# A change to a kernel

A Trainium2 kernel in Tile. Each change is traced through the code before it is run; then its result is given, and at the end why.

## The inputs

From the reference program:

~~~python
D_MODEL = 1024
BATCH = 1
SEQ = 512
DEPTH = 2
GRID_W = 64
CTX_LEN = 256
N_AB_LAYERS = (DEPTH + 1) // 2
N_SSD_LAYERS = DEPTH // 2
HGRN_HEADS = 4
HGRN_DK = 128
HGRN_DV = 128
HGRN_WIDTH = HGRN_HEADS * HGRN_DK
GLA_CHUNK = 32
NA_HEADS = 8
NA_DH = 64
NA_WIDTH = NA_HEADS * NA_DH
NA_KR = 8
NA_KC = 16
NA_QCB = 16
NA_NCB = GRID_W // NA_QCB
NA_BAND_W = NA_QCB + NA_KC
AB_IN = 5 * HGRN_WIDTH + 3 * NA_WIDTH
AB_MIX = HGRN_HEADS * HGRN_DV + NA_WIDTH
SSD_INNER = 2 * D_MODEL
SSD_HEADDIM = 64
SSD_HEADS = SSD_INNER // SSD_HEADDIM
SSD_GROUPS = 8
SSD_HPG = SSD_HEADS // SSD_GROUPS
SSD_STATE = 128
SSD_CONV = 5
SSD_CHUNK = 64
SSD_CONV_DIM = SSD_INNER + 2 * SSD_GROUPS * SSD_STATE
SSD_IN = SSD_INNER + SSD_CONV_DIM + 2 * SSD_HEADS
N_EXPERTS = 16
EXPERT_FF = 1024
CAPACITY_FACTOR = 2
RMS_EPS = 1e-6
NEG_INF = -1e30
F32 = jnp.float32
kernel_name = 'hybrid_hgrn2_natten_ssd_ecmoe_dit'
_drawn_inputs = setup_inputs
def setup_inputs(seed: int = 0) -> dict:
    key = jax.random.key(seed)
    ks = iter(jax.random.split(key, 32))
    D = D_MODEL
    def nrm(shape, s):
        return jax.random.normal(next(ks), shape, F32) * s
    u_dt = jax.random.uniform(next(ks), (N_SSD_LAYERS, 2, SSD_HEADS), F32)
    dt0 = jnp.exp(u_dt * (math.log(0.1) - math.log(1e-3)) + math.log(1e-3))
    a_init = jax.random.uniform(next(ks), (N_SSD_LAYERS, 2, SSD_HEADS), F32, 1.0, 16.0)
    return {
        'x': nrm((BATCH, SEQ, D), 1.0),
        'c': nrm((BATCH, D), 1.0),
        'ctx': nrm((BATCH, CTX_LEN, D), 1.0),
        'c_ctx': nrm((D,), 1.0),
        'ada_w': nrm((DEPTH, D, 6 * D), 0.5 * D ** -0.5),
        'ada_b': nrm((DEPTH, 6 * D), 0.02),
        'norm_g': 1.0 + nrm((DEPTH, 2, D), 0.02),
        'final_g': 1.0 + nrm((D,), 0.02),
        'ab_w_in': nrm((N_AB_LAYERS, D, AB_IN), D ** -0.5),
        'ab_w_out': nrm((N_AB_LAYERS, AB_MIX, D), AB_MIX ** -0.5),
        'hgrn_lb_logits': nrm((2, N_AB_LAYERS + 1, HGRN_WIDTH), 0.1),
        'hgrn_onorm_g': 1.0 + nrm((N_AB_LAYERS, HGRN_DV), 0.02),
        'na_rpb': nrm((N_AB_LAYERS, NA_HEADS, 2 * NA_KR - 1, 2 * NA_KC - 1), 0.1),
        'ssd_w_in': nrm((N_SSD_LAYERS, D, SSD_IN), D ** -0.5),
        'ssd_conv_w': nrm((N_SSD_LAYERS, SSD_CONV, SSD_CONV_DIM), SSD_CONV ** -0.5),
        'ssd_conv_b': nrm((N_SSD_LAYERS, SSD_CONV_DIM), 0.02),
        'ssd_a_log': jnp.log(a_init),
        'ssd_dt_bias': dt0 + jnp.log(-jnp.expm1(-dt0)),
        'ssd_d': 1.0 + nrm((N_SSD_LAYERS, SSD_HEADS), 0.1),
        'ssd_norm_g': 1.0 + nrm((N_SSD_LAYERS, SSD_INNER), 0.02),
        'ssd_w_out': nrm((N_SSD_LAYERS, SSD_INNER, D), SSD_INNER ** -0.5),
        'moe_router': nrm((DEPTH, D, N_EXPERTS), D ** -0.5),
        'moe_w1': nrm((DEPTH, N_EXPERTS, D, EXPERT_FF), D ** -0.5),
        'moe_w3': nrm((DEPTH, N_EXPERTS, D, EXPERT_FF), D ** -0.5),
        'moe_w2': nrm((DEPTH, N_EXPERTS, EXPERT_FF, D), EXPERT_FF ** -0.5),
    }
def setup_inputs(seed=0):
    import zlib
    import numpy as np
    out = dict(_drawn_inputs(seed))
    spreads = {}
    factors = {'norm_g': 4.77,
     'final_g': 7.937,
     'hgrn_lb_logits': 8.0,
     'hgrn_onorm_g': 8.0,
     'na_rpb': 8.0,
     'ssd_conv_b': 24.44,
     'ssd_d': 38.952,
     'ssd_norm_g': 46.498}
    for name, (base, spread) in spreads.items():
        noise = np.random.default_rng([zlib.crc32(name.encode()), seed]).standard_normal(out[name].shape)
        drawn = base * np.exp(spread * noise) if base else spread * noise
        out[name] = jnp.asarray(drawn.astype(out[name].dtype))
    for name, factor in factors.items():
        out[name] = (out[name] * factor).astype(out[name].dtype)
    return out
~~~

## The kernel

This version passes the check below. Parts that the changes do not touch are left out, as marked.

~~~python
from contextlib import ExitStack
import numpy as np
import concourse.bass as bass
import concourse.tile as tile
from concourse import mybir
from concourse.masks import make_identity
from concourse._compat import with_exitstack
F32 = mybir.dt.float32
F32R = mybir.dt.float32r
I32 = mybir.dt.int32
U32 = mybir.dt.uint32
AF = mybir.ActivationFunctionType
ALU = mybir.AluOpType
AX = mybir.AxisListType
PSUM = bass.MemoryType.PSUM
DRAM = bass.MemoryType.DRAM
D = 1024
KT = 8
LAT = 512
CTX = 256
TOK = LAT + CTX
NTL = LAT // 128
NTC = CTX // 128
NT = NTL + NTC
EPS = 1e-6
WP = 2
NEXP = 16
VEC_ROWS = {}
# ... lines 29 to 34 left out
FC = 640
W1, W2 = ((None, None, None, None, None, None, 2, 0), (0, 0, 0, 4, 4, 4, 4, 4)), 8
NAD, NH, NE, NL = (0, 0, 0, 0, 0, 1, 1, 1), 4, 6, 4
NVEC = -(-(_r + 64) // 128) * 128
@with_exitstack
def kernel_body(ctx: ExitStack, tc: tile.TileContext, A: dict, out: bass.AP):
    nc = tc.nc
    V, S, G, T, SY = nc.vector, nc.scalar, nc.gpsimd, nc.tensor, nc.sync
    const = ctx.enter_context(tc.tile_pool(name="const", bufs=1))
    wpool = ctx.enter_context(tc.tile_pool(name="wpool", bufs=WP))
    ps = ctx.enter_context(tc.tile_pool(name="ps", bufs=1, space=PSUM))
    dram = ctx.enter_context(tc.tile_pool(name="dram", bufs=1, space=DRAM))
    def bank(tag, bufs, shape=None, name=None):
        return ps.tile(shape or [128, 512], F32, tag=tag, bufs=bufs, name=name or tag)
    def o_bank(shape=None):
        return bank("o", 1, shape)
    def mm_bank(shape=None):
        return bank("mm", 3, shape)
    def tp_bank(shape=None):
        return bank("tp", 2, shape)
    def at_bank(shape=None):
        return bank("at", 2, shape)
    def mm(o, l, r, start, stop, **k):
        return T.matmul(o, l, r, start=start, stop=stop, skip_group_check=True, **k)
    ident = const.tile([128, 128], F32, name="ident")
    make_identity(nc, ident)
    def tr(o, i):
        k, b = i.shape[0], i.base_partition()
        if o.base_partition():
            return mm(o, i, ident[b:b + k, b:b + k], True, True)
        else:
            return T.transpose(o, i, ident[b:b + k, b:b + k])
    vecT = const.tile([128, NVEC], F32, name="vecT")
    with tc.tile_pool(name="vload", bufs=1) as vl:
        v = vl.tile([128, NVEC // 128, 128], F32, name="vrow")
# ... lines 70 to 74 left out
    def vec(n, i0=0, cnt=None):
        r, c = VEC_ROWS[n]
        return vecT[:, r + i0: r + (i0 + cnt if cnt is not None else c)]
    sT = const.tile([128, KT, 32], F32, name="sT")
# ... lines 79 to 82 left out
    def clear(p):
        n = p.shape[-1] * (p.shape[-2] if len(p.shape) > 2 else 1)
        o = p if len(p.shape) > 2 else p.rearrange("p (a b) -> p a b", b=128)
        mm(o, zero, zero.unsqueeze(1).to_broadcast([128, n // 128, 128]), True, False)
    def warm(n, after=None):
        p = bank("o", 1, [128, 512], "warm")
        if after is not None:
            if after.dtype == F32:
                mm(p[:64, :after.shape[-1]], vecT[:after.shape[0], NVEC - 64:], after, True, True)
            else:
                r = after.bitcast(mybir.dt.bfloat16)
                mm(p[:64, :r.shape[-1]], zero[:r.shape[0], :64], r, True, True)
        for _ in range(n):
            mm(p.rearrange("p (a b) -> p a b", b=128), zero, zero.unsqueeze(1).to_broadcast([128, 4, 128]), True, True)
    negh = const.tile([128, 8], F32, name="negh")
    G.memset(negh, -0.5)
    sm = ctx.enter_context(tc.tile_pool(name="sm", bufs=2))
    def rsqrt(ms, n, scale, pool=sm, parts=128):
        t = pool.tile([128, n], F32, tag="rs_t", name="rs_t")[:parts]
        y = pool.tile([128, n], F32, tag="rs_y", name="rs_y")[:parts]
        z = pool.tile([128, n], F32, tag="rs_z", name="rs_z")[:parts]
        V.tensor_scalar(t, ms, scale, EPS, op0=ALU.mult, op1=ALU.add)
        G.tensor_tensor(y, t, negh[:parts, :n], ALU.pow)
        V.tensor_tensor(z, y, y, ALU.mult)
        V.tensor_tensor(z, z, t, ALU.mult)
        V.tensor_scalar(z, z, -0.5, 1.5, op0=ALU.mult, op1=ALU.add)
        V.tensor_tensor(y, y, z, ALU.mult)
        return y
    modT = [const.tile([128, 48, 2], F32, name=f"modT{l}") for l in range(2)]
    sel = const.tile([128, 2, 2], F32, name="sel")
    i4 = ident.rearrange("p (t r q) -> p t r q", t=2, r=2)
    V.tensor_tensor(sel, i4[:, :, 0, :2], i4[:, :, 1, :2], ALU.add)
    sel4 = const.tile([128, NEXP], F32, name="sel4")
# ... lines 116 to 118 left out
    def ada_unit(l, u, pool, w=None, bank=tp_bank, eng=None):
        p = bank([128, 128])
        if w is None:
            w = pool.tile([128, KT, 256], F32, tag="w", name="w_ada")
# ... lines 123 to 127 left out
        row = sm.tile([128, 128], F32, name="ada_row", bufs=1)
# ... lines 129 to 139 left out
    def more_ada(n, pool=wpool, bank=tp_bank):
        for _ in range(min(n, len(ada_left))):
            ada_unit(*ada_left.pop(0), pool, bank=bank)
    AB = {}
    def mod_tiles(l, n):
        a = const.tile([128, 8, 2], F32, tag=f"A{n}", name=f"A{l}{n}")
        AB[l, n] = (a, modT[l][:, 3 * n * 8:(3 * n + 1) * 8, :])
        return AB[l, n]
    def mod_part(l, n, k0, k1):
        V.scalar_tensor_tensor(AB[l, n][0][:, k0:k1, :], modT[l][:, (3 * n + 1) * 8 + k0:(3 * n + 1) * 8 + k1, :], 1.0,
                               vec("ng", (l * 2 + n) * 8 + k0, k1 - k0).unsqueeze(2).to_broadcast([128, k1 - k0, 2]),
                               op0=ALU.add, op1=ALU.mult)
    def mod_ab(l, n):
        mod_tiles(l, n)
        mod_part(l, n, 0, 8)
    def row_bcast(dst, col, parts=(0, 128)):
        p0, p1 = parts
        n = dst.shape[-1] // 128
        for h in range(0, n, 4):
            q = tp_bank([128, 4, 128])
            for k in range(h, min(n, h + 4)):
                T.transpose(q[:, k - h, :], col(k).to_broadcast([128, 128]), ident)
            m = min(n, h + 4) - h
            S.copy(dst[p0:p1, h * 128:(h + m) * 128], q[p0:p1, :m, :].rearrange("p a b -> p (a b)"))
    rights = []
    ctx.callback(lambda: [s.close() for s in reversed(rights)])
    def alloc_right(name, bufs):
        st = ExitStack()
        rights.append(st)
        return st.enter_context(tc.tile_pool(name=name, bufs=bufs, side="right"))
    def release_right():
        rights.pop().close()
    class Router:
        def __init__(self, l, nt, pool, xd=None, xnd=None, place=None):
# ... lines 174 to 177 left out
            self.wr = pool.tile([128, KT, NEXP], F32, name="wr")
            S.dma_start(out=self.wr, in_=A["router"][l].rearrange("(k p) e -> p k e", p=128))
            self.tk = [pool.tile([128, 256], F32, name=f"tk{i}") for i in range(2)]
# ... lines 181 to 184 left out
            self.wa = pool.tile([128, n, KT, 32], F32, name="wra")
            G.memset(self.wa, 0.0)
            self.wb = pool.tile([128, n, NEXP], F32, name="wrb")
# ... lines 188 to 191 left out
            row = pool.tile([2, NEXP], F32, name="wrow")
# ... lines 193 to 198 left out
        def features(self, i, x):
            if self.place is not None and i % 2:
                f = self.place.rearrange("p (k c) -> p k c", k=KT)
            elif self.place is not None:
                f = self.pool.tile([128, KT, 128], F32, tag="xs", name="fT")
            else:
                f = self.pool.tile([128, KT, 128], F32, tag="ye", bufs=2, name="fT")
# ... lines 206 to 211 left out
        def norm(self, i, x):
            pool, row = self.pool, slice(i * 128, (i + 1) * 128)
            if self.xd is not None:
                SY.dma_start(out=self.xd[row, :], in_=x)
            junk = pool.tile([128, D], F32, tag="oT", name="rjunk")
            ss = pool.tile([128, 1], F32, name="rss", bufs=2)
            S.activation(junk, x, AF.Square, accum_out=ss)
            r = self.r[i] = pool.tile([128, 1], F32, name="rr", bufs=6)
            V.tensor_copy(r, rsqrt(ss, 1, 1.0 / D))
            xn = pool.tile([128, D], F32, tag="xg", bufs=XB if self.both else 2, name="xn")
            V.tensor_scalar(xn, x, r, None, op0=ALU.mult)
            self.put = SY.dma_start(out=self.xnd[row, :], in_=xn)
        def logits(self, i):
            f, s = self.fT.pop(i), int(i >= NTL)
            p = at_bank([128, 128])
            for k in range(KT):
                o = k % 4 * 32
                mm(p[o:o + 32, :], self.wa[:, s, k, :], f[:, k, :], k < 4, k >= 4)
            t = self.lg[i] = self.pool.tile([128, 128], F32, tag=("xs", "oh")[self.l], name="lgT", bufs=2)
            S.copy(t, p)
        def scores(self, i):
# ... lines 233 to 235 left out
            lg = self.pool.tile([128, NEXP], F32, name="lg", bufs=2)
            nm = self.pool.tile([128, 2], F32, name="rnm", bufs=2)
# ... lines 238 to 247 left out
        def top(self):
            rp = self.pool
            gate = const.tile([128, NEXP], F32, tag="gateS", name=f"gateS{self.l}")
            R = 80 if self.both else 48
            top = rp.tile([128, 64], F32, name="top")
            ix = rp.tile([128, 64], U32, name="ix")
            ixf = rp.tile([128, 64], F32, name="ixf")
# ... lines 255 to 263 left out
            rv = rp.tile([128, 2, 64], F32, name="rv")
# ... lines 265 to 276 left out
            m = rp.tile([128, 2, 2, NEXP], F32, name="tkm")
            f = rp.tile([128, NEXP], F32, name="tkf")
# ... lines 279 to 284 left out
            if self.both:
                idx = const.tile([128, NEXP], I32, name="idxS")
# ... lines 287 to 294 left out
            idx = const.tile([128, 2, NEXP // 2], F32, tag="idxS", name="idxP")
# ... lines 296 to 301 left out
    class Loader:
        def __init__(self, l):
            def up(e):
                return [A[w][l, e, c * 256:(c + 1) * 256, :] for c in range(4) for w in ("w1", "w3")]
            def down(e):
                return [A["w2"][l, e, c * 256:(c + 1) * 256, :] for c in range(4)]
            self.left = up(0)
            for e in range(1, NEXP):
                self.left += down(e - 1) + up(e) if l and e == NEXP - 1 else up(e) + down(e - 1)
            self.left += down(NEXP - 1)
            self.slots, self.once, self.n, self.ready = [], [], 0, []
        def add(self, pool, n):
            self.slots += [pool] * n
        def fetch(self, n=1, eng=SY):
            for _ in range(n):
                if self.once:
                    w = self.once.pop(0)
                else:
                    w = self.slots[self.n % len(self.slots)].tile([128, 2, D], F32, tag="w", name="w_moe")
                    self.n += 1
                eng.dma_start(out=w, in_=self.left.pop(0).rearrange("(k p) f -> p k f", p=128))
                self.ready.append(w)
        def load_ada(self, n):
            r = []
            for l, u in [ada_left.pop(0) for _ in range(n)]:
                w = self.spare([128, KT, 256], F32)
                SY.dma_start(out=w, in_=A["ada_w"][l, :, u * 256:(u + 1) * 256].rearrange("(k p) f -> p k f", p=128))
                r.append((l, u, None, w))
            return r
        def spare(self, shape, dtype):
            self.n += 1
            return self.slots[(self.n - 1) % len(self.slots)].tile(shape, dtype, tag="w", name="spare")
        def get(self):
            if not self.ready:
                self.fetch()
            return self.ready.pop(0)
    def land(x, i, kept, s):
        for j in range(2):
            p = mm_bank()
            cs = slice(j * 512, (j + 1) * 512)
            for n, (oh, t) in enumerate(kept):
                land_mm[0] = mm(p, oh[s, i * 128:(i + 1) * 128], t[s, cs], n == 0, n == len(kept) - 1)
            V.tensor_tensor(x[i][:, cs], x[i][:, cs], p, ALU.add)
        return x[i]
    def moe_both(gate, idx, xd, xnd, ld, mp, mq):
        a, b = AB[0, 1]
        m5 = mp.tile([128, D], F32, tag="gate", bufs=2, name="m5")
# ... lines 349 to 351 left out
        def rows_of(e):
            xg = mp.tile([128, D], F32, tag="xg", bufs=XB, name="xg")
            g = G.indirect_dma_start(out=xg[:96, :], out_offset=None, in_=xnd[:, :],
                                     in_offset=bass.IndirectOffsetOnAxis(ap=idx[:96, e:e + 1], axis=0))
            gathered.append(g)
            return xg
        def up(e, xg):
            xs = mp.tile([128, KT, 96], F32, tag="xs", bufs=2, name="xs")
# ... lines 360 to 369 left out
            B = [mm_bank() for _ in range(3)]
# ... lines 371 to 376 left out
                    def u(bk, pos, w, t, j):
                        up_mm[0] = mm(B[bk][pos * 32:(pos + 1) * 32, :], xs[:, k, t * 32:(t + 1) * 32],
                           w[:, kk, j * 512:(j + 1) * 512], *f)
# ... lines 380 to 389 left out
            ha = mp.tile([128, 512], F32, tag="h", bufs=4, name="ha")
            hb = mp.tile([128, 512], F32, tag="h", bufs=4, name="hb")
# ... lines 392 to 396 left out
        def turn(hab):
            ha, hb = hab
            hh = mq.tile([128, KT, 96], F32R, bufs=2, name="hT_h")
            hl = mq.tile([128, KT, 96], F32R, bufs=2, name="hT_l")
# ... lines 401 to 412 left out
        def down(e, hT):
            hh, hl = hT
            y = [at_bank() for _ in range(2)]
            for c in range(4):
                w2 = ld.get()
                for kk in range(2):
                    k = c * 2 + kk
                    if e < NEXP - 1:
                        wh, wl = (mp.tile([128, D], F32R, tag="big", bufs=6, name="w2_s") for _ in range(2))
# ... lines 422 to 431 left out
            ye = mp.tile([128, D], F32, tag="ye", bufs=2, name="ye")
# ... lines 433 to 439 left out
        def scatter(e, ye):
            G.indirect_dma_start(out=xd[:, :], out_offset=bass.IndirectOffsetOnAxis(ap=idx[:96, e:e + 1], axis=0),
                                 in_=ye[:96, :], in_offset=None, compute_op=ALU.add)
        def keep(e, ye):
            f = mp.tile([128, 1], F32, name="oh_i")
            t = mp.tile([128, TOK], F32, tag="gate", bufs=2, name="oh_t")
            o = mp.tile([128, TOK], F32R, tag="xs", bufs=2, name="oh")
            G.iota(t, pattern=[[1, TOK]], base=0, channel_multiplier=0, allow_small_or_imprecise_dtypes=True)
            V.tensor_copy(f[:96], idx[:96, e:e + 1])
            V.tensor_scalar(o[:96], t[:96], f[:96], None, op0=ALU.is_equal)
            h, lo = (mp.tile([128, D], F32R, tag="xg", bufs=XB, name="ye_s") for _ in range(2))
            S.copy(h[:96], ye[:96])
            V.tensor_tensor(lo[:96], ye[:96], h[:96].bitcast(F32), ALU.subtract)
            kept[:] = [(o, h), (o, lo)]
# ... lines 454 to 472 left out
        for i in range(NT):
            x.append(mp.tile([128, D], F32, tag="big", bufs=6, name="x_moe"))
# ... lines 475 to 477 left out
        def ada(n, mm_):
            with tc.issue_after(mm_.ins):
                for _ in range(min(n, len(late))):
                    ada_unit(*late.pop(0), eng=S)
# ... lines 482 to 487 left out
    def moe_lat(gate, idx, row, x, r, xnd, ld, mp, gt, after):
        a, b = AB[1, 1]
        ohs, kept, y2 = [], [], [None]
        def rows_of(n):
            xg = mp.tile([128, D], F32, tag="xg", bufs=2, name="xg")
            G.indirect_dma_start(out=xg, out_offset=None, in_=xnd[:, :],
                                 in_offset=bass.IndirectOffsetOnAxis(ap=row[:, n:n + 1], axis=0))
            return xg
        def pick(n):
            oh = mp.tile([128, LAT], F32R, name="oh", bufs=2)
# ... lines 498 to 510 left out
            xs[0] = mp.tile([128, KT, 128], F32, name="xs")
# ... lines 512 to 529 left out
        def up(e):
            s = slice(e % 2 * 64, e % 2 * 64 + 64)
            B = [mm_bank() for _ in range(2)]
# ... lines 533 to 541 left out
            ha = mp.tile([128, 512], F32, tag="h", bufs=HB, name="ha")
# ... lines 543 to 545 left out
        def turn(ha):
            q = tp_bank([128, 4, 128])
            for k in range(4):
                tr(q[:, k, :], ha[:, k * 128:(k + 1) * 128])
            S.copy(hT, q)
            return hT.rearrange("p a (b c) -> p a b c", b=2)
        def down(e, hT):
# ... lines 553 to 562 left out
            if e % 2 == 0:
                y2[0] = mp.tile([128, 2, D], F32R, tag="pair", name="y_s")
# ... lines 565 to 575 left out
        iota = mp.tile([128, LAT], F32, name="iota")
        G.iota(iota, pattern=[[1, LAT]], base=0, channel_multiplier=0, allow_small_or_imprecise_dtypes=True)
        o2 = mp.tile([128, 2, NTL, 128], F32, tag="oT", name="o2")
# ... lines 579 to 584 left out
        for e in range(NEXP):
# ... lines 586 to 594 left out
            if e == 1:
                gx[0] = gt.tile([128, 2, D], F32, tag="gate", name="m5")
# ... lines 597 to 604 left out
    def split(raw, n):
        w = []
        for q in range(2):
            r = raw[:, q * 4:(q + 1) * 4, :]
            t = wsp_cur[0].tile([128, 2, 4, n], F32R, tag="w", name="w_s")
            wh, wl = t[:, 0], t[:, 1]
            S.copy(wh, r)
            V.tensor_tensor(wl, r, wh.bitcast(F32), ALU.subtract)
            w.append((wh, wl))
        return w
    def load_split(src, n=256):
        raw = wpool.tile([128, 8, n], F32, tag="w", name="w_raw")
        SY.dma_start(out=raw, in_=src.rearrange("(k p) f -> p k f", p=128))
        return split(raw, n)
    def cols(src, c0s):
        def fill(raw):
            n = 256 // len(c0s)
            for i, c0 in enumerate(c0s):
                SY.dma_start(out=raw[:, :, i * n:(i + 1) * n],
                             in_=src[:, c0:c0 + n].rearrange("(k p) f -> p k f", p=128))
        return fill
    def wide(t):
        return t.rearrange("p (k a) f -> p k (a f)", a=2)
    def rows(src, k0, c0):
        def fill(raw):
            SY.dma_start(out=wide(raw), in_=src[k0 * 128:(k0 + 4) * 128, c0:c0 + 512]
                         .rearrange("(k p) f -> p k f", p=128))
        return fill
    class Stream:
        def __init__(self, chunks):
            self.left, self.raw, self.ready = list(chunks), [], []
            self.load()
            self.load()
        def load(self):
            if self.left and len(self.raw) < WP:
                raw = wpool.tile([128, 8, 256], F32, tag="w", name="w_raw")
                self.left.pop(0)(raw)
                self.raw.append(raw)
        def ahead(self):
# ... lines 644 to 647 left out
            t = wsp_cur[0].tile([128, 2, 4, 256], F32R, tag="w", name="w_s")
# ... lines 649 to 655 left out
        def get(self):
            while len(self.ready) < 2:
                self.ahead()
            w, self.ready = self.ready, []
            return w
        def get_rows(self):
            return [tuple(wide(t)[:, k] for t in hl) for hl in self.get() for k in range(2)]
    def split_evac(dh, dl, p, a, b, eng, pool):
        S.activation(dh, p, AF.Identity, bias=b, scale=a)
        t = pool.tile([128, 512], F32, tag="h", bufs=4, name="sp_t")[:, :p.shape[-1]]
        V.tensor_scalar(t, p, a, b, op0=ALU.mult, op1=ALU.add)
        eng.tensor_tensor(dl, t, dh.bitcast(F32), ALU.subtract)
    def normalise(tiles, pool):
        ss = pool.tile([128, 8], F32, name="ss")
        junk = pool.tile([128, D], F32, tag="xg", bufs=XB, name="junk")
        nt = len(tiles)
        for i, x in enumerate(tiles):
            S.activation(junk, x, AF.Square, accum_out=ss[:, i:i + 1])
        for i0, i1 in ((0, NTL), (NTL, nt)):
            if i1 > i0:
                r = rsqrt(ss[:, i0:i1], i1 - i0, 1.0 / D)
                for i in range(i0, i1):
                    V.tensor_scalar(tiles[i], tiles[i], r[:, i - i0:i - i0 + 1], None, op0=ALU.mult)
# ... lines 679 to 692 left out
    fm_last = [None]
    def gemm_fm(w, c0, lat=True, ctxp=True, m=128):
        xh, xl = xh_cur[0], xl_cur[0]
        pl = mm_bank([128, 512]) if lat else None
# ... lines 697 to 706 left out
    def gemm_tm(w, i, p):
        xh, xl = xh_cur[0], xl_cur[0]
        s = slice(i * 128, (i + 1) * 128)
        for k in range(KT):
            h, lo = (t[:, k % 4, :] for t in w[k // 4])
            mm(p, xh[:, k, s], h, k == 0, False)
            mm(p, xh[:, k, s], lo, False, False)
            mm(p, xl[:, k, s], h, False, k == KT - 1)
    with ExitStack() as mb, ExitStack() as mx:
        wsp = mb.enter_context(tc.tile_pool(name="wsp", bufs=4))
        xst = mx.enter_context(ExitStack())
        xT = xst.enter_context(tc.tile_pool(name="xT", bufs=1))
        xh = xT.tile([128, KT, TOK], F32R, tag="xh", name="xh")
        xl = xT.tile([128, KT, TOK], F32R, tag="xl", name="xl")
        wsp_cur[0], xh_cur[0], xl_cur[0] = wsp, xh, xl
        with tc.tile_pool(name="x0p", bufs=1, side="right") as x0p:
            xnT = x0p.tile([128, KT, TOK], F32, name="xnT")
            with tc.tile_pool(name="a0p", bufs=4, side="right") as a0p:
                tiles = []
                for i in range(NT):
                    x = x0p.tile([128, D], F32, name=f"x0_{i}")
# ... lines 728 to 737 left out
                for k in range(KT):
# ... lines 739 to 742 left out
                    t = x0p.tile([128, TOK], F32, name="sp_t", bufs=3)
# ... lines 744 to 749 left out
        mixd = dram.tile([KT, 128, TOK], F32, name="mixd")
        gst = mx.enter_context(ExitStack())
        gi = gst.enter_context(tc.tile_pool(name="gla_in", bufs=1, side="right"))
# ... lines 753 to 757 left out
        with tc.tile_pool(name="na", bufs=1, side="right") as na:
            nvc = na.tile([128, NTC, 512], F32, name="nvc")
            nvd = dram.tile([LAT, 512], F32, name="nvd")
# ... lines 761 to 773 left out
            for i, p in enumerate(p6):
                if i < NTL:
                    t = na.tile([128, 512], F32, tag="pe", name="nvs", bufs=3)
# ... lines 777 to 782 left out
            def softmax_tail(pS, nm, n):
                pe = na.tile([128, 512], F32, name="pe", bufs=3)
                se = na.tile([128, 2], F32, name="se", bufs=3)
                w = 512 // n
                for i in range(n):
                    S.activation(pe[:, i * w:(i + 1) * w], pS[:, i * w:(i + 1) * w], AF.Exp,
                                 bias=nm[:, i:i + 1], scale=1.0, accum_out=se[:, i:i + 1])
                V.reciprocal(se[:, :n], se[:, :n])
                for i in range(n):
                    V.tensor_scalar(pe[:, i * w:(i + 1) * w], pe[:, i * w:(i + 1) * w], se[:, i:i + 1], None,
                                    op0=ALU.mult)
                return pe
            for pr in range(4):
                bias = []
                for e in range(2):
                    t = na.tile([128, 3, 256], F32, name="bias", bufs=3)
# ... lines 799 to 803 left out
                vb = na.tile([128, 4, 2, 128], F32, name="vb", bufs=2)
# ... lines 805 to 810 left out
                kk = [gi.tile([128, 2, TOK], F32R, tag="v", bufs=2, name="kk") if pr % 2 == 0 else
                      na.tile([128, 2, TOK], F32R, name=f"kk{e}") for e in range(2)]
# ... lines 813 to 822 left out
                q2 = [gi.tile([128, TOK], F32R, tag="z", bufs=6, name="q_s") for _ in range(2)]
                qt_ = na.tile([128, TOK], F32, name="qt")
# ... lines 825 to 832 left out
                om = na.tile([128, TOK], F32, name="om")
                pO = bank("o", 1, [128, 4, 128])
                clear(pO)
                for j in range(4):
# ... lines 837 to 839 left out
                    for e in range(2):
# ... lines 841 to 849 left out
                        nm = na.tile([128, 2], F32, name="nm", bufs=3)
# ... lines 851 to 855 left out
                        pts_e = na.tile([128, 4, 128], F32, name="ptT", bufs=3)
# ... lines 857 to 869 left out
                for e in range(2):
# ... lines 871 to 875 left out
                    nm = na.tile([128, 2], F32, name="nm", bufs=3)
# ... lines 877 to 882 left out
                    pts_e = na.tile([128, 2, 256], F32, name="ptT", bufs=3)
# ... lines 884 to 891 left out
        with tc.tile_pool(name="gla", bufs=1, side="right") as gl:
            NCH = TOK // 32
            mask = gl.tile([128, TOK], mybir.dt.bfloat16, name="cmask")
            G.memset(mask, 1.0)
            G.memset(mask.rearrange("p (c t) -> p c t", t=32)[:, :, 0:1], 0.0)
            tri = [gl.tile([128, 128], F32, name=f"tri{d}") for d in range(2)]
# ... lines 898 to 903 left out
            mx_ = gl.tile([128, 2, 4], F32, name="lb_m")
            ex = gl.tile([128, 2, 2, 4], F32, name="lb_e")
            lb = gl.tile([128, 2, 4], F32, name="lb")
            om = gl.tile([128, 2, 4], F32, name="om")
            nom = gl.tile([128, 2, 4], F32, name="nom")
# ... lines 909 to 917 left out
            def tm_chunk(tag, bufs, silu):
                o = gi.tile([128, NT, 256], F32, tag=tag, bufs=bufs, name=tag)
# ... lines 920 to 930 left out
            def fm_pair(fn, tag, bufs):
                w = ws.get()
                r = []
                for e in range(2):
                    pl, pc = gemm_fm(w, e * 128)
                    o = gi.tile([128, TOK], F32, tag=tag, bufs=bufs, name=tag)
                    S.activation(o[:, :LAT], pl, fn)
                    S.activation(o[:, LAT:], pc, fn)
                    r.append(o)
                    ws.ahead()
                return r
            def ch(t):
                return t.rearrange("p (c t) -> p c t", t=32)
            def bc(s, n=32):
                return s.to_broadcast(list(s.shape[:-1]) + [n])
            def prep(hp, e, d):
# ... lines 947 to 949 left out
                cum = gl.tile([128, TOK], F32, name="cum", bufs=2)
# ... lines 951 to 956 left out
                q = gl.tile([128, 4, TOK], F32, name="Q", bufs=2)
                q4 = gl.tile([128, 6, 32], F32, name="Q4", bufs=2)
                kin = gl.tile([128, TOK], F32, name="kin", bufs=2)
# ... lines 960 to 965 left out
                ecl = gl.tile([128, NCH, 1], F32, name="ecl", bufs=2)
                enl = gl.tile([128, NCH, 1], F32, name="enl", bufs=2)
                wsb = gl.tile([128, 6, 4, 1], F32, name="wsb", bufs=2)
# ... lines 969 to 994 left out
            def chain(hp, e, d, po, ops):
# ... lines 996 to 999 left out
                ksT = gl.tile([128, NT, 128], F32, name="ksT", bufs=2)
# ... lines 1001 to 1005 left out
                at = gl.tile([128, NT, 128], F32, name="AT", bufs=1)
# ... lines 1007 to 1022 left out
                sx = gl.tile([128, 5, 128], F32, name="SX", bufs=2)
# ... lines 1024 to 1044 left out
            def finish(hp, e, po):
                h, g = 2 * hp + e, st[hp]["g"]
                r_ = []
                for t0, t1 in ((0, NTL), (NTL, NT)):
                    n = t1 - t0
                    p_ = po[t0 > 0][:, :n, :]
                    oe = gl.tile([128, n, 128], F32, name=f"oe{n}")
                    ms = gl.tile([128, 4], F32, name="oms", bufs=2)
# ... lines 1053 to 1059 left out
            def store(hp, e, oes):
                h = 2 * hp + e
                ostg = gl.tile([128, TOK], F32, name="ostg")
# ... lines 1063 to 1082 left out
            def gemms(hp, what):
                if what == "z":
                    z = st[hp].setdefault("z", [])
                    z.append(fm_pair(AF.Sigmoid, "z", 6))
                elif what == "q":
                    st[hp]["q"] = fm_pair(AF.Silu, "qs", 2)
                elif what == "v":
                    st[hp]["v"] = tm_chunk("v", 2, False)
                else:
                    st[hp]["g"] = tm_chunk("g", 1, True)
# ... lines 1093 to 1100 left out
            for n, (hp, e, d) in enumerate(seq_):
# ... lines 1102 to 1118 left out
                if n == 5:
                    xst.close()
                    mixp = mb.enter_context(tc.tile_pool(name="mix", bufs=6))
                    for i in order:
                        mix[i] = mixp.tile([128, 2, KT, 128], F32R, tag="w", name="mix")
                        t = gi.tile([128, 6, 128], F32, tag="z", bufs=6, name="mixin")
# ... lines 1125 to 1149 left out
        xd = dram.tile([TOK, D], F32, name="xd")
        xnd = dram.tile([TOK, D], F32, name="xnd")
# ... lines 1152 to 1154 left out
        for i in order:
            x[i] = op.tile([128, D], F32, tag="big", bufs=6, name=f"x_res{i}")
# ... lines 1157 to 1164 left out
        for s in range(2):
            gr = op.tile([128, D], F32, tag="gate", bufs=2, name=f"gate{s}")
            row_bcast(gr, lambda k: modT[0][:, 16 + k, s:s + 1])
            gate.append(gr)
        def residual(i, p, cs, eng):
            t = op.tile([128, 512], F32, tag="h", bufs=4, name="ytmp")
            V.tensor_tensor(t, p, gate[i >= NTL][:, cs], ALU.mult)
            eng.tensor_tensor(x[i][:, cs], x[i][:, cs], t, ALU.add)
# ... lines 1173 to 1195 left out
        oq = mb.enter_context(tc.tile_pool(name="outq", bufs=1))
# ... lines 1197 to 1206 left out
    with ExitStack() as mb:
        wsp = wsp_cur[0] = mb.enter_context(tc.tile_pool(name="wsp1", bufs=3))
        gt = mb.enter_context(tc.tile_pool(name="gate1", bufs=1))
        mx = mb.enter_context(ExitStack())
        xT = mx.enter_context(tc.tile_pool(name="xT1", bufs=1))
        xh = xT.tile([128, KT, TOK], F32R, tag="xh", name="xh1")
        xl = xT.tile([128, KT, TOK], F32R, tag="xl", name="xl1")
# ... lines 1214 to 1220 left out
        yd = dram.tile([16, 128, LAT], F32, name="yd")
        acd = dram.tile([64, LAT], F32, name="acd")
        lad = dram.tile([64, 4], F32, name="lad")
        with ExitStack() as sx:
            sp = sx.enter_context(tc.tile_pool(name="ssc", bufs=1, side="right"))
            tri = [sp.tile([128, 128], F32, name=f"stri{d}") for d in range(2)]
            for d in range(2):
                sgn = 1 - 2 * d
                G.memset(tri[d], 1.0)
                G.affine_select(out=tri[d], in_=tri[d], pattern=[[sgn, 128]], compare_op=ALU.is_ge, fill=0.0,
                                base=0, channel_multiplier=-sgn)
            ones = sp.tile([128, 1], F32, name="ones")
            G.memset(ones, 1.0)
            cwh = sp.tile([128, 160], F32, name="cwh")
            cbh = sp.tile([128, 32], F32, name="cbh")
            V.tensor_scalar(cwh, vec("cw"), 0.5, None, op0=ALU.mult)
            V.tensor_scalar(cbh, vec("cb"), 0.5, None, op0=ALU.mult)
            acT = sp.tile([128, NTL, 64], F32, name="acT")
            adT = sp.tile([128, NTL, 64], F32, name="adT")
            weT = sp.tile([128, NT, 64], F32, name="weT")
            eb = sp.tile([128, 64, 4], F32, name="eb")
            sp = sx.enter_context(tc.tile_pool(name="ssd", bufs=1, side="right"))
# ... lines 1243 to 1245 left out
            dt = sp.tile([64, TOK], F32, tag="xw", name="dt")
            e_ = sp.tile([64, TOK], F32, tag="mt", bufs=2, name="dte")
            l_ = sp.tile([64, TOK], F32, tag="mt", bufs=2, name="dtl")
            ac = sp.tile([64, TOK], F32, tag="st", name="ac")
            msk = sp.tile([64, TOK], F32, tag="zs", name="dmask")
            na_ = sp.tile([64, 1], F32, name="nega")
# ... lines 1252 to 1266 left out
            ad = sp.tile([64, LAT], F32, tag="y", bufs=2, name="ad")
# ... lines 1268 to 1270 left out
            for d in range(2):
                q = slice(d * 32, (d + 1) * 32)
                for t0, t1 in ((0, LAT), (LAT, TOK)):
                    o, i = ac[q, t0:t1], e_[q, t0:t1]
                    if d:
                        o, i = o[:, ::-1], i[:, ::-1]
                    V.tensor_tensor_scan(o, msk[q, t0:t1], i, 0.0, ALU.mult, ALU.add)
            V.tensor_tensor(ad, ac[:, :LAT], ad, ALU.subtract)
            lat_ = sp.tile([64, 4], F32, name="la")
            for d in range(2):
                q = slice(d * 32, (d + 1) * 32)
                for t0, t1, n in ((0, LAT, 4), (LAT, TOK, 1)):
                    v3 = ac[q, t0:t1].rearrange("p (c t) -> p c t", c=n)
                    w = v3.shape[2]
                    la = v3[:, :, w - 1:w] if d == 0 else v3[:, :, 0:1]
# ... lines 1286 to 1290 left out
            S.activation(l_, l_, AF.Exp)
            V.tensor_tensor(l_, l_, dt, ALU.mult)
            S.dma_start(out=acd[:, :], in_=ac[:, :LAT])
            S.dma_start(out=eb.rearrange("p a b -> p (a b)"),
                        in_=lad.rearrange("a b -> (a b)").partition_broadcast(128))
            S.activation(eb, eb, AF.Exp)
            for t, o, n in ((ac, acT, NTL), (ad, adT, NTL), (l_, weT, NT)):
                q = tp_bank([128, 8, 64])
# ... lines 1299 to 1301 left out
            us = [sp.tile([128, 776], F32, name=f"u{i}") for i in range(2)]
            for u in us:
                G.memset(u, 0.0)
            def conv(pl, pc, cblk, dst, nu):
# ... lines 1306 to 1310 left out
                acc = sp.tile([128, 770], F32, name="acc", bufs=2)
# ... lines 1312 to 1319 left out
            def norm_group(g, ys, sqs):
                spare_bank = at_bank if g < 7 else lambda shape: bank("o", 1, shape)
                pm = spare_bank([128, 4])
                for c in range(4):
                    for m in range(2):
                        mm(pm[:, c:c + 1], sqs[m][:, c * 128:(c + 1) * 128], ones, m == 0, m == 1)
                r = rsqrt(pm, 4, 1.0 / 256)
                pr_ = spare_bank([128, 4, 128])
                for c in range(4):
                    T.transpose(pr_[:, c, :], r[:, c:c + 1].to_broadcast([128, 128]), ident)
                for m in range(2):
                    blk = g * 2 + m
                    V.scalar_tensor_tensor(ys[m], ys[m], vec("sng", blk, 1), pr_.rearrange("p a b -> p (a b)"),
                                           op0=ALU.mult, op1=ALU.mult)
                    SY.dma_start(out=yd[blk], in_=ys[m])
            nu, tail = 0, None
            for g in range(8):
                xg = sp.tile([128, 2, TOK], F32, name="xg", bufs=2)
                bT = sp.tile([128, TOK], F32, name="bT")
                cT = sp.tile([128, LAT], F32, name="cT", bufs=2)
                zs = sp.tile([128, 2, LAT], F32, tag="zs", name="zs")
                xk = sp.tile([128, NT, 256], F32, name="xk", bufs=2)
                bk = sp.tile([128, NT, 128], F32, name="bk")
# ... lines 1343 to 1351 left out
                raw = wpool.tile([128, 8, 256], F32, tag="w", name="w_raw")
# ... lines 1353 to 1375 left out
                for c in range(4):
                    cs = slice(c * 128, (c + 1) * 128)
                    mm(p[:, c, :], bT[:, cs], cT[:, cs], True, True)
                cb = []
                for d in range(2):
                    t = sp.tile([128, 4, 128], F32, name=f"cb{d}")
                    V.tensor_tensor(t, p, tri[d].unsqueeze(1).to_broadcast([128, 4, 128]), ALU.mult)
                    cb.append(t)
                xw = sp.tile([128, NT, 2, 256], F32, name="xw")
                we = weT.rearrange("p t (d g h) -> p t d g h", d=2, g=8)[:, :, :, g, :]
                ebg = eb.rearrange("p (d g h) c -> p d g h c", d=2, g=8)[:, :, g, :, :]
                for i in (4, 5, 0, 3, 1, 2):
# ... lines 1388 to 1392 left out
                st = sp.tile([128, 4, 2, 256], F32, name="st")
# ... lines 1394 to 1420 left out
                if g == 7:
                    mx.close()
                    yp = mb.enter_context(tc.tile_pool(name="yA", bufs=3))
                    ld = Loader(1)
                    ld.add(mb.enter_context(tc.tile_pool(name="yC", bufs=3)), 3)
# ... lines 1426 to 1428 left out
                for m in range(2):
                    py = bank("o", 1, [128, 4, 128])
                    clear(py)
                    hm = slice(m * 128, (m + 1) * 128)
                    for d in range(2):
                        col = d * 32 + g * 4 + m * 2
                        R = sp.tile([128, 2, 4, 128], F32, name="R", bufs=2)
                        S.dma_start(out=R.rearrange("p h a b -> p (h a b)"),
                                    in_=acd[col:col + 2, :].rearrange("h t -> (h t)").partition_broadcast(128))
                        mt = sp.tile([128, 2, 4, 128], F32, name="mt", bufs=2)
                        for hh in range(2):
                            for c in range(4):
                                h = col + hh
                                V.tensor_scalar(mt[:, hh, c, :], R[:, hh, c, :], acT[:, c, h:h + 1], adT[:, c, h:h + 1],
                                                op0=ALU.min, op1=ALU.subtract)
                        S.activation(mt, mt, AF.Exp)
                        V.tensor_tensor(mt, mt, cb[d].unsqueeze(1).to_broadcast([128, 2, 4, 128]), ALU.mult)
                        S.activation(R, R, AF.Exp)
                        G.tensor_tensor(R, R, cT.rearrange("p (a b) -> p a b", a=4).unsqueeze(1).to_broadcast([128, 2, 4, 128]),
                                        ALU.mult)
                        def heads(c, w, r, last):
                            for hh in range(2):
                                mm(py[hh * 64:(hh + 1) * 64, c, :], w[:, hm][:, hh * 64:(hh + 1) * 64], r[:, hh, c, :], False, last)
                        for c in range(4):
                            heads(c, xk[:, c], mt, False)
                        for n in range(4):
                            heads(n if d == 0 else 3 - n, st[:, n, d], R, True)
                    y = sp.tile([128, LAT], F32, name="y", bufs=2)
                    sq = sp.tile([128, LAT], F32, name="ysq", bufs=2)
                    blk = g * 2 + m
                    V.scalar_tensor_tensor(y, xg[:, m, :LAT], vec("dsk", blk, 1), py.rearrange("p a b -> p (a b)"),
                                           op0=ALU.mult, op1=ALU.add)
                    V.scalar_tensor_tensor(y, y, 0.5, zs[:, m, :], op0=ALU.mult, op1=ALU.mult)
                    S.activation(sq, y, AF.Square)
                    sqs.append(sq)
                    ys.append(y)
                tail = lambda g=g, ys=ys, sqs=sqs: norm_group(g, ys, sqs)
                more_ada(min(2, len(ada_left) - NL))
            tail()
            y2 = {}
            def load_y(j, pool, tag, bufs, weights=0):
                y = y2[j] = yp.tile([128, 2, 2, LAT], F32R, tag="w", name="y_s")
                for m in range(2):
                    t = pool.tile([128, 770] if tag == "acc" else [128, LAT], F32, tag=tag, name="yin", bufs=bufs)[:, :LAT]
                    g = SY.dma_start(out=t, in_=yd[2 * j + m])
                    S.copy(y[:, m, 0], t)
                    V.tensor_tensor(y[:, m, 1], t, y[:, m, 0].bitcast(F32), ALU.subtract)
                with tc.issue_after(g.ins):
                    ld.fetch(weights)
                return g
            ws = Stream([rows(A["ssd_w_out"], k0, c0) for c0, ks in ((0, (0, 4, 8)), (512, (8,)), (0, (12,)), (512, (12, 0, 4))) for k0 in ks])
            def project(banks, k0, first, last, done=None):
                wo = ws.get_rows()
                def add(i, kk):
                    y, m, (h, lo), s = y2[(k0 + kk) // 2], kk % 2, wo[kk], slice(i * 128, (i + 1) * 128)
                    mm(banks[i], y[:, m, 0, s], h, first and kk == 0, False)
                    mm(banks[i], y[:, m, 0, s], lo, False, False)
                    mm(banks[i], y[:, m, 1, s], h, False, last and kk == 3)
# ... lines 1487 to 1496 left out
            gx = gt.tile([128, 2, D], F32, tag="gate", name="gate1")
# ... lines 1498 to 1519 left out
        ld.once = [op.tile([128, 2, D], F32, tag="pair", name="w_once")]
        load_y(0, *st_, 1)
        x = [op.tile([128, D], F32, tag="big", bufs=4, name=f"x_res1{i}") for i in range(NTL)]
        for i in range(NTL):
            g = SY.dma_start(out=x[i], in_=xd[i * 128:(i + 1) * 128, :])
        def residual(i, p, cs, eng):
            t = op.tile([128, 512], F32, tag="h", bufs=HB, name="ytmp")
            V.tensor_tensor(t, p, gr[:, cs], ALU.mult)
            eng.tensor_tensor(x[i][:, cs], x[i][:, cs], t, ALU.add)
        for i, p in enumerate(banks):
            residual(i, p, slice(0, 512), G)
        xnd = dram.tile([LAT, D], F32, name="xnd1")
        rt = Router(1, NTL, op, xnd=xnd, place=ft)
        def done(i):
            residual(i, banks2[i], slice(512, 1024), V)
            rt.features(i, x[i])
            rt.norm(i, x[i])
            if i >= 1:
                rt.logits(i - 1)
            if i >= 2:
                rt.scores(i - 2)
# ... lines 1541 to 1546 left out
        ld.add(mb.enter_context(tc.tile_pool(name="wB1b", bufs=1)), 1)
# ... lines 1548 to 1551 left out
        with tc.issue_after(g.ins):
            ld.fetch(len(ld.slots) - ld.n + len(ld.once))
            ld.once = [gt.tile([128, 2, D], F32, tag="gate", name="w_once")]
# ... lines 1555 to 1563 left out
        def load_fg(ld):
            ld.fetch(len(ld.left))
            t = ld.spare([128, 2, D], F32)
            fin.extend((t[:, 0, :], t[:, 1, :]))
            G.dma_start(out=fin[0], in_=A["final_g"].partition_broadcast(128))
        landed = moe_lat(g1, i1, r1, x, rt.r, xnd, ld, op, gt, load_fg)
    fg, junk = fin
    for i in range(NTL):
        x = landed(i)
        ss = sm.tile([128, 1], F32, name="fss")
        S.activation(junk, x, AF.Square, accum_out=ss)
# ... lines 1575 to 1583 left out
    def put(n, v):
        r, c = VEC_ROWS[n]
        v = np.ascontiguousarray(v).reshape(c, -1)
        rows[r:r + c, :v.shape[1]] = v
# ... lines 1588 to 1621 left out
def kernel(**inputs):
# ... lines 1623 to 1626 left out
    for name, a in layout(inputs).items():
        a = np.ascontiguousarray(a)
        arrays[f"in_{name}_dram"] = a
        aps[name] = nc.dram_tensor(f"in_{name}_dram", a.shape, mybir.dt.from_np(a.dtype), kind="ExternalInput").ap()
    out = nc.dram_tensor("out_0_dram", (1, LAT, D), F32, kind="ExternalOutput").ap()
# ... lines 1632 to 1636 left out
~~~

## The check

Each version is built for the chip and then run in the instruction-level simulator with its race detector on. The run must end, and the outputs must be finite and agree with the reference within bounds. A version can fail by a data race, a semaphore race, a deadlock, NaN or inf, wrong values, a read of memory that it has not written, or a refusal by the build. The simulator fills memory that was never written with NaN and refuses most reads of bytes that still belong to an earlier tile. Tile gives a tile its slot at its first write; tiles of one tag take their slots in the order in which the code first writes them, while other ready work may be reordered; a deadlock over slots is found when the kernel is built.

## Change 1, to the kernel above

~~~diff
--- before.py
+++ after.py
@@ -1226,8 +1226,8 @@
             tri = [sp.tile([128, 128], F32, name=f"stri{d}") for d in range(2)]
             for d in range(2):
                 sgn = 1 - 2 * d
-                G.memset(tri[d], 1.0)
-                G.affine_select(out=tri[d], in_=tri[d], pattern=[[sgn, 128]], compare_op=ALU.is_ge, fill=0.0,
+                G.memset(tri[d], 0.0)
+                G.affine_select(out=tri[d], in_=tri[d], pattern=[[sgn, 128]], compare_op=ALU.is_ge, fill=-1e30,
                                 base=0, channel_multiplier=-sgn)
             ones = sp.tile([128, 1], F32, name="ones")
             G.memset(ones, 1.0)
@@ -1235,8 +1235,7 @@
             cbh = sp.tile([128, 32], F32, name="cbh")
             V.tensor_scalar(cwh, vec("cw"), 0.5, None, op0=ALU.mult)
             V.tensor_scalar(cbh, vec("cb"), 0.5, None, op0=ALU.mult)
-            acT = sp.tile([128, NTL, 64], F32, name="acT")
-            adT = sp.tile([128, NTL, 64], F32, name="adT")
+            adN = sp.tile([128, NTL, 64], F32, name="adN")
             weT = sp.tile([128, NT, 64], F32, name="weT")
             eb = sp.tile([128, 64, 4], F32, name="eb")
             sp = sx.enter_context(tc.tile_pool(name="ssd", bufs=1, side="right"))
@@ -1275,7 +1274,7 @@
                     if d:
                         o, i = o[:, ::-1], i[:, ::-1]
                     V.tensor_tensor_scan(o, msk[q, t0:t1], i, 0.0, ALU.mult, ALU.add)
-            V.tensor_tensor(ad, ac[:, :LAT], ad, ALU.subtract)
+            V.tensor_tensor(ad, ad, ac[:, :LAT], ALU.subtract)
             lat_ = sp.tile([64, 4], F32, name="la")
             for d in range(2):
                 q = slice(d * 32, (d + 1) * 32)
@@ -1294,7 +1293,7 @@
             S.dma_start(out=eb.rearrange("p a b -> p (a b)"),
                         in_=lad.rearrange("a b -> (a b)").partition_broadcast(128))
             S.activation(eb, eb, AF.Exp)
-            for t, o, n in ((ac, acT, NTL), (ad, adT, NTL), (l_, weT, NT)):
+            for t, o, n in ((ad, adN, NTL), (l_, weT, NT)):
                 q = tp_bank([128, 8, 64])
                 for i in range(n):
                     tr(q[:, i, :], t[:, i * 128:(i + 1) * 128])
@@ -1376,11 +1375,8 @@
                 for c in range(4):
                     cs = slice(c * 128, (c + 1) * 128)
                     mm(p[:, c, :], bT[:, cs], cT[:, cs], True, True)
-                cb = []
-                for d in range(2):
-                    t = sp.tile([128, 4, 128], F32, name=f"cb{d}")
-                    V.tensor_tensor(t, p, tri[d].unsqueeze(1).to_broadcast([128, 4, 128]), ALU.mult)
-                    cb.append(t)
+                cb = sp.tile([128, 4, 128], F32, name="cb")
+                S.copy(cb, p)
                 xw = sp.tile([128, NT, 2, 256], F32, name="xw")
                 we = weT.rearrange("p t (d g h) -> p t d g h", d=2, g=8)[:, :, :, g, :]
                 ebg = eb.rearrange("p (d g h) c -> p d g h c", d=2, g=8)[:, :, g, :, :]
@@ -1430,29 +1426,33 @@
                     py = bank("o", 1, [128, 4, 128])
                     clear(py)
                     hm = slice(m * 128, (m + 1) * 128)
+                    def heads(c, w, r, last):
+                        for hh in range(2):
+                            mm(py[hh * 64:(hh + 1) * 64, c, :], w[:, hm][:, hh * 64:(hh + 1) * 64], r[:, hh, c, :], False, last)
+                    mts, Rs = [], []
                     for d in range(2):
                         col = d * 32 + g * 4 + m * 2
                         R = sp.tile([128, 2, 4, 128], F32, name="R", bufs=2)
                         S.dma_start(out=R.rearrange("p h a b -> p (h a b)"),
                                     in_=acd[col:col + 2, :].rearrange("h t -> (h t)").partition_broadcast(128))
                         mt = sp.tile([128, 2, 4, 128], F32, name="mt", bufs=2)
-                        for hh in range(2):
-                            for c in range(4):
-                                h = col + hh
-                                V.tensor_scalar(mt[:, hh, c, :], R[:, hh, c, :], acT[:, c, h:h + 1], adT[:, c, h:h + 1],
-                                                op0=ALU.min, op1=ALU.subtract)
-                        S.activation(mt, mt, AF.Exp)
-                        V.tensor_tensor(mt, mt, cb[d].unsqueeze(1).to_broadcast([128, 2, 4, 128]), ALU.mult)
+                        V.tensor_tensor(mt, R, tri[d][:, None, None, :].to_broadcast([128, 2, 4, 128]), ALU.add)
                         S.activation(R, R, AF.Exp)
                         G.tensor_tensor(R, R, cT.rearrange("p (a b) -> p a b", a=4).unsqueeze(1).to_broadcast([128, 2, 4, 128]),
                                         ALU.mult)
-                        def heads(c, w, r, last):
-                            for hh in range(2):
-                                mm(py[hh * 64:(hh + 1) * 64, c, :], w[:, hm][:, hh * 64:(hh + 1) * 64], r[:, hh, c, :], False, last)
-                        for c in range(4):
-                            heads(c, xk[:, c], mt, False)
-                        for n in range(4):
-                            heads(n if d == 0 else 3 - n, st[:, n, d], R, True)
+                        for hh in range(2):
+                            for c in range(4):
+                                S.activation(mt[:, hh, c, :], mt[:, hh, c, :], AF.Exp, bias=adN[:, c, col + hh:col + hh + 1])
+                        mts.append(mt)
+                        Rs.append(R)
+                    V.tensor_tensor(mts[0], mts[0], mts[1], ALU.add)
+                    V.tensor_tensor(mts[0], mts[0], cb.unsqueeze(1).to_broadcast([128, 2, 4, 128]), ALU.mult)
+                    for n in range(4):
+                        heads(n, st[:, n, 0], Rs[0], False)
+                    for n in range(4):
+                        heads(3 - n, st[:, n, 1], Rs[1], False)
+                    for c in range(4):
+                        heads(c, xk[:, c], mts[0], True)
                     y = sp.tile([128, LAT], F32, name="y", bufs=2)
                     sq = sp.tile([128, LAT], F32, name="ysq", bufs=2)
                     blk = g * 2 + m
~~~

### Trace

1. The hunks in order.
   - Hunk 1: `tri[d]`, [128,128] in pool "ssc", changes from 1/0 to 0/-1e30.
   - Hunk 2: `acT` and `adT` go and `adN` [128,4,64] arrives in the same pool.
   - Hunk 3: the operands of the subtraction into `ad` (tag "y") are swapped.
   - Hunk 4: the transpose loop drops `ac` and sends `ad` to `adN`, through a "tp" bank.
   - Hunk 5: `cb0` and `cb1`, masked products, become one unmasked `cb` written by `S.copy(cb, p)`.
   - Hunk 6: `heads` moves up. Both directions' `R` and `mt` (bufs=2 each) are kept, the mask is added before the exponential, the two `mt` are summed and multiplied by `cb`, and the matmuls into `py` (bank "o") are reordered.

2. The mask. For d=0, `sgn` is 1, so the selected quantity is j - p >= 0. Column j is the target position and partition p the source, because `mm(p[:, c, :], bT[:, cs], cT[:, cs], ...)` puts bT's token on the partition. Kept elements retain the memset value, now 0.0, and the others take -1e30. For d=1 the test is p - j >= 0. These are the positions that held 1.0 and 0.0 before, so the additive mask covers the same set. `tri` in pool "ssc" is printed in use only in the two changed places. The earlier `tri` in pool "gla" is a different tile.

3. The sign of `ad`. Call the value placed in it by the omitted lines 1268 to 1270 L. Before, `ad` = ac - L, and the exponent was min(R, ac_s) - (ac_s - L_s). Now `V.tensor_tensor(ad, ad, ac[:, :LAT], ALU.subtract)` gives L - ac, and the activation adds it as bias: R_t + mask + L_s - ac_s. Where the mask is 0, the two agree whenever R_t <= ac_s.
   Does that hold? The scan runs forward for q = 0..31, and reversed through `o[:, ::-1]` for q = 32..63. The old form needed the min only for the side that its multiplicative mask removed. If the increments are negative decays, the kept side has t >= s forward and t <= s backward, with R_t <= ac_s in both. The line that forms the increments is left out. The inter-chunk factor `S.activation(R, R, AF.Exp)` applies exp to ac itself, which fits non-positive sums. On the kept side the min then had no effect, and on the diagonal R equals ac_s exactly.

4. Could the removed min let an overflow through? On the dropped side the true exponent could be large and positive, for example +300. The mask is added first, in `V.tensor_tensor(mt, R, tri[d]..., ALU.add)`, giving -1e30 in fp32, and the bias of a few hundred vanishes against it. The Trainium skill's page "ScalarE: Activation LUTs" says that the instruction computes func(scale*in+bias) and that exp is about 0 far negative, with -Inf giving 0. The input is finite and the result is 0. No inf arises, so no 0*inf arises at the later multiply by `cb`.

5. Does rounding suffer? On the kept side R + 0 is exact, and R + (L - ac) rounds at the size of ac, as (min) - (ac - L) did. The error is of the same order.

6. `adN` contents. The loop tuple `((ad, adN, NTL), (l_, weT, NT))` transposes `t[:, i*128:(i+1)*128]` for i = 0..3 from [64,128] to [128,64] in `q[:, i, :]`. The evacuation line is left out, but it serves `o` generically. Index check: d=0, g=0, m=0 has col=0, so columns 0 and 1. d=1, g=3, m=1 has col=32+12+2=46, so 46 and 47. d=1, g=7, m=1 has col=62, so 62 and 63, the last of 64. The old index h = col + hh is the same. `acd[col:col + 2, :]` supplies the same rows to R. `acd` is still written by `S.dma_start(out=acd[:, :], in_=ac[:, :LAT])`, which reads `ac` and not `ad`.

7. Are `acT` or `adT` used elsewhere? The printed lines hold no further use. The omitted lines 1388 to 1392 and 1394 to 1420 cannot be checked. The printed preparations for them are `we` and `ebg`, which come from `weT` and `eb`.

8. Legality of new operands. `tri[d][:, None, None, :].to_broadcast([128, 2, 4, 128])` has free steps 0, 0, 1, with partitions from dim 0 unchanged. That is three free dims, within the three that a VectorE two-tensor instruction takes. `None` in an index is a form that the language allows on an access pattern. Both SBUF inputs start at partition 0. The bias `adN[:, c, col+hh:col+hh+1]` is [128,1] fp32 in SBUF, an allowed pointer operand. `S.copy(cb, p)` reads PSUM on ScalarE, and `cb` matches p's [128,4,128]. Its reader, `cb.unsqueeze(1).to_broadcast`, has the shape form the old code used per direction.

9. The mathematics of the sum. Old: sum over d of X^T (M_d * tri_d * CB). New: X^T ((M_0 + M_1) * CB), with the mask inside M_d. The stationary operand `xk[:, c]` is independent of d, so the sum may be taken first. The diagonal is kept in both directions, before and after. The state terms are `heads(n, st[:, n, 0], Rs[0], False)` and `heads(3 - n, st[:, n, 1], Rs[1], False)`, which reproduce `n if d == 0 else 3 - n` for n = 0 (0 and 3) through n = 3 (3 and 0).

10. Accumulation flags. `clear(py)` issues start=True over the whole 512 columns and 128 partitions, so all bits are set with zeros in place. Every `heads` matmul passes start False and adds. The stop flag now lies only on the final `xk` matmuls, one per (c, hh), each after both state terms for that region. The Trainium skill's PSUM page states that the last flag has no effect on the bits. `heads` closes over `py` and `hm`, both rebound before it in each m.

11. Slots, asked as a question: can keeping two pairs alive deadlock with bufs=2? In m=0, R0, mt0, R1 and mt1 take both slots of each tag. All their readers are written before m=1 requests R again: R0 and R1 in the state matmuls, mts[1] in the add, mts[0] in the final `heads`. The third R waits only on earlier work. The Activation queue's DMA for it waits on PE, which waits on exponentials already queued ahead. No reader of m=0 depends on anything of m=1, so there is no cycle. The early users of tag "mt", `dte` and `dtl`, have their last reads before the g loop. `ad` in tag "y" is last read by the transposes, also before it.

12. Order on R: VectorE reads R into `mt`, ScalarE overwrites R in place, and GpSimd multiplies it. Each is a tracked dependency on the same tile. GpSimd touches only SBUF. The in-place exponentials cover all eight (hh, c) slices of `mt` before the add reads the whole. Nothing is read unwritten.

13. Space: one [128,4,64] tile (1 KiB per partition) and one 2 KiB `cb` tile disappear, and nothing grows.

14. Weighing. No fault was found. The riskiest access is the unclamped exponential in `mt`; it is closed by the -1e30 added on VectorE before `S.activation(..., AF.Exp, bias=adN[...])`. What remains is the double-None broadcast and the omitted lines that might still name a removed tile. The forecast is that the version passes.

Verdict before the run: it passes the check (chance of passing: 90 in 100).

### Result

The version passed the check. It also gave the right result on a Trainium2 chip.

## Why change 1 passed

A near version produced NaN or inf:

~~~text
NonfiniteError: dt.float32@R_11539_set:[[1024, 128], [1, 128]]_acted has 782 nonfinite elements, 4.77294921875%
~~~

From that version to this one (the hunks that bear on the fault; 2 others are left out):

~~~diff
--- before.py
+++ after.py
@@ -1227,6 +1227,6 @@
             for d in range(2):
                 sgn = 1 - 2 * d
-                G.memset(tri[d], 1.0)
-                G.affine_select(out=tri[d], in_=tri[d], pattern=[[sgn, 128]], compare_op=ALU.is_ge, fill=0.0,
+                G.memset(tri[d], 0.0)
+                G.affine_select(out=tri[d], in_=tri[d], pattern=[[sgn, 128]], compare_op=ALU.is_ge, fill=-1e30,
                                 base=0, channel_multiplier=-sgn)
             ones = sp.tile([128, 1], F32, name="ones")
@@ -1331,10 +1332,4 @@
                                            op0=ALU.mult, op1=ALU.mult)
                     SY.dma_start(out=yd[blk], in_=ys[m])
-            def decay(mt, R, col):
-                for hh in range(2):
-                    for c in range(4):
-                        S.activation(mt[:, hh, c, :], R[:, hh, c, :], AF.Exp, bias=adN[:, c, col + hh:col + hh + 1])
-            def masked(mt, cb):
-                V.scalar_tensor_tensor(mt, mt, 1e30, cb.unsqueeze(1).to_broadcast([128, 2, 4, 128]), op0=ALU.min, op1=ALU.mult)
             nu, tail = 0, None
             for g in range(8):
@@ -1381,9 +1376,6 @@
                     cs = slice(c * 128, (c + 1) * 128)
                     mm(p[:, c, :], bT[:, cs], cT[:, cs], True, True)
-                cb = []
-                for d in range(2):
-                    t = sp.tile([128, 4, 128], F32, name=f"cb{d}")
-                    V.tensor_tensor(t, p, tri[d].unsqueeze(1).to_broadcast([128, 4, 128]), ALU.mult)
-                    cb.append(t)
+                cb = sp.tile([128, 4, 128], F32, name="cb")
+                S.copy(cb, p)
                 xw = sp.tile([128, NT, 2, 256], F32, name="xw")
                 we = weT.rearrange("p t (d g h) -> p t d g h", d=2, g=8)[:, :, :, g, :]
@@ -1445,18 +1437,21 @@
                                     in_=acd[col:col + 2, :].rearrange("h t -> (h t)").partition_broadcast(128))
                         mt = sp.tile([128, 2, 4, 128], F32, name="mt", bufs=2)
-                        decay(mt, R, col)
-                        masked(mt, cb[d])
+                        V.tensor_tensor(mt, R, tri[d][:, None, None, :].to_broadcast([128, 2, 4, 128]), ALU.add)
                         S.activation(R, R, AF.Exp)
                         G.tensor_tensor(R, R, cT.rearrange("p (a b) -> p a b", a=4).unsqueeze(1).to_broadcast([128, 2, 4, 128]),
                                         ALU.mult)
+                        for hh in range(2):
+                            for c in range(4):
+                                S.activation(mt[:, hh, c, :], mt[:, hh, c, :], AF.Exp, bias=adN[:, c, col + hh:col + hh + 1])
                         mts.append(mt)
                         Rs.append(R)
                     V.tensor_tensor(mts[0], mts[0], mts[1], ALU.add)
+                    V.tensor_tensor(mts[0], mts[0], cb.unsqueeze(1).to_broadcast([128, 2, 4, 128]), ALU.mult)
                     for n in range(4):
                         heads(n, st[:, n, 0], Rs[0], False)
+                    for n in range(4):
+                        heads(3 - n, st[:, n, 1], Rs[1], False)
                     for c in range(4):
-                        heads(c, xk[:, c], mts[0], False)
-                    for n in range(4):
-                        heads(3 - n, st[:, n, 1], Rs[1], True)
+                        heads(c, xk[:, c], mts[0], True)
                     y = sp.tile([128, LAT], F32, name="y", bufs=2)
                     sq = sp.tile([128, LAT], F32, name="ysq", bufs=2)
~~~

The kernel used to bound the exponent with `op0=ALU.min`. With that removed, the easiest place to break is the exponential on the side a direction drops, where R minus the source's sum can be large and positive. `V.tensor_tensor(mt, R, tri[d]..., ALU.add)` puts -1e30 there before `AF.Exp` with bias `adN`, so the result is 0. On the kept side the mask adds 0.0, and the old min is inactive if the sums only fall along the scan.

The near version shows what that line prevents. Its `decay` ran `S.activation(mt[:, hh, c, :], R[:, hh, c, :], AF.Exp, bias=...)` on unmasked R. `masked` applied the 1e30 limit and the 0/1 mask in `cb[d]` only afterwards. The message names an `_acted` pattern on R of 128 by 128 with row step 1024. That is one (hh, c) slice, and of the printed activations only the one in `decay` reads R by such slices; 782 of 16384 is the stated 4.77294921875%. The run stopped at the activation, before the later min could bound anything. The deciding rule comes from the message: an intermediate may not be nonfinite, even if a later instruction would clamp it.

The sum over directions is sound because `xk[:, c]` does not depend on d, and `clear(py)` makes every later matmul add.

The trace in hindsight. The forecast was right. Step 4 decided it: the mask is added first, so the dropped side reaches `AF.Exp` near -1e30 and gives 0. Recounted: columns 0 to 63 of `adN`, 1 KiB for its [128,4,64] tile, 2 KiB for `cb`, and the block order 3 - n all hold. Step 3 rested on left-out lines for the sign of the increments and for what `ad` holds before the subtraction. Steps 6 and 7 rested on the unseen evacuation and unseen uses of `acT` and `adT`. The pass settles those doubts, and also that the build accepts the double-None broadcast of step 8. The near run confirms that the overflow feared in step 4 is real on unmasked R.

To carry over. When a clamp before an exponential is replaced by a mask, check that the mask is applied to the exponent rather than to the result, because this check refuses an inf even when a later min or zero factor would remove it.
